# A change to a kernel

A Trainium2 kernel in Tile. Each change is traced through the code before it is run; then its result is given, and at the end why.

## The inputs

From the reference program:

~~~python
D_MODEL = 1024
BATCH = 1
SEQ = 1024
DEPTH = 2
GRID_W = 64
CTX_LEN = 256
HEAD_DIM = 64
BRANCH_W = D_MODEL // 2
MIX_W = 2 * BRANCH_W
NA_HEADS = BRANCH_W // HEAD_DIM
NA_WIN_ROWS = 8
NA_WIN_COLS = 16
GQA_HEADS = BRANCH_W // HEAD_DIM
GQA_KV_HEADS = 2
GQA_GROUP = GQA_HEADS // GQA_KV_HEADS
GQA_KV_W = GQA_KV_HEADS * HEAD_DIM
ROPE_THETA = 10000.0
ROPE_FREQS = HEAD_DIM // 4
Q_BLOCK = 128
RWKV_HEADS = BRANCH_W // HEAD_DIM
DECAY_LORA = 32
ICLR_LORA = 32
HY_WIDTH = BRANCH_W
HY_ORDER = 2
HY_POS_BANDS = 16
HY_POS_DIM = 1 + 2 * HY_POS_BANDS
HY_FILTER_HIDDEN = 64
HY_DECAY_TARGET = 1e-2
HY_FAST_DECAY_PCT = 0.3
HY_SLOW_DECAY_PCT = 1.5
NORM_EPS = 1e-6
RWKV_GN_EPS = 64e-5
N_ATTN_LAYERS = (DEPTH + 1) // 2
N_REC_LAYERS = DEPTH // 2
ATTN_SPLITS = (BRANCH_W, BRANCH_W, BRANCH_W, BRANCH_W, BRANCH_W, GQA_KV_W, GQA_KV_W, BRANCH_W)
ATTN_IN = 6 * BRANCH_W + 2 * GQA_KV_W
RWKV_SHIFT_W = 3 * BRANCH_W + 2 * DECAY_LORA + 2 * ICLR_LORA
~~~

The reference program's inputs, by name, type and shape:

~~~text
x: float32 [1, 1024, 1024]
c: float32 [1, 1024]
ctx: float32 [1, 256, 1024]
c_ctx: float32 [1024]
attn_norm: float32 [1, 1024]
attn_ada_w: float32 [1, 1024, 3072]
attn_ada_b: float32 [1, 3072]
attn_w_in: float32 [1, 1024, 3328]
na_rpb: float32 [1, 8, 15, 31]
gqa_q_gain: float32 [1, 64]
gqa_k_gain: float32 [1, 64]
attn_w_out: float32 [1, 1024, 1024]
rec_norm: float32 [1, 1024]
rec_ada_w: float32 [1, 1024, 3072]
rec_ada_b: float32 [1, 3072]
rec_w_in: float32 [1, 1024, 4224]
rwkv_mu: float32 [1, 1664]
rwkv_w0: float32 [1, 2, 512]
rwkv_w_up: float32 [1, 2, 32, 512]
rwkv_a0: float32 [1, 2, 512]
rwkv_a_up: float32 [1, 2, 32, 512]
rwkv_k_k: float32 [1, 512]
rwkv_k_a: float32 [1, 512]
rwkv_r_k: float32 [1, 8, 64]
rwkv_gn_w: float32 [1, 512]
rwkv_gn_b: float32 [1, 512]
hy_short: float32 [1, 3, 1536]
hy_w1: float32 [1, 33, 64]
hy_b1: float32 [1, 64]
hy_w2: float32 [1, 64, 64]
hy_b2: float32 [1, 64]
hy_w3: float32 [1, 64, 2048]
hy_b3: float32 [1, 2048]
hy_skip: float32 [1, 2, 512]
rec_w_out: float32 [1, 1024, 1024]
final_norm: float32 [1024]
~~~

## The kernel

This version passes the check below. Parts that the changes do not touch are left out, as marked.

~~~python
import math
from contextlib import ExitStack
from itertools import chain
import numpy as np
import concourse.bass as bass
import concourse.tile as tile
from concourse import mybir
F32 = mybir.dt.float32
F32R = mybir.dt.float32r
AF = mybir.ActivationFunctionType
ALU = mybir.AluOpType
AX = mybir.AxisListType
PSUM = bass.MemoryType.PSUM
DRAM = bass.MemoryType.DRAM
D = 1024
NL = 1024
NC_ = 256
NT = NL + NC_
KT = D // 128
BIG = 1.0e30
CHUNKS = [(0, 256), (256, 512), (768, 512)]
def constants():
# ... lines 23 to 36 left out
    cs, sn = np.cos(ang.astype(np.float64)), np.sin(ang.astype(np.float64))
# ... lines 38 to 42 left out
    for ty in range(2):
        for g in range(4):
            c0 = (0, 8, 24, 32)[g]
# ... lines 46 to 93 left out
    win = np.exp(-tn[:, None] * np.abs(dl)).astype(f32)
    order = (4 * np.arange(256).reshape(2, 1, 128) + np.arange(4).reshape(1, 4, 1)).reshape(-1)
    c["k_feats"] = np.ascontiguousarray(feats[order].T)
    c["k_win"] = win[order].reshape(8, 128, 512)
    c["k_ident2"] = np.concatenate([np.eye(64), np.eye(64)], 0).astype(np.float32)
    return c
COL0 = (0, 8, 24, 32)
STG, STP = 5, 4
FB = 2
PB = (1, 1, 1, 1, 1)
HPACE = [(2,1),(3,1),(4,0),(5,0),(8,1),(9,1),(6,2),(7,2),(10,1),(11,1),(12,1),(13,1),(14,0),(15,0)]
FG = (2, 1, 1, 1)
PACE = (5,3,3,3)
NX = 3
XA = 0
A4, B3 = (4, 5, 6, 7), (0, 1, 2)
PLAN = {b: [(b - 29, A4, False)] for b in range(29, 37)}
PLAN[35].append((0, B3, False))
PLAN[36].append((1, B3, False))
PLAN[37] = [(t, (0, 1, 2, 3), True) for t in (6, 7)]
PLAN[38] = [(t, (0, 1, 2, 3), True) for t in (4, 5)]
# ... lines 115 to 123 stand in the diff
    def evac(self, out, in_, w=(1, 1)):
        self.rr += 1
        if self.rr % (w[0] + w[1]) < w[0]:
            self.nc.vector.tensor_copy(out=out, in_=in_)
        else:
            self.nc.scalar.copy(out=out, in_=in_)
    def split(self, hi, lo, full, hi_eng="s", lo_eng="p"):
        nc = self.nc
        if hi_eng == "s":
            nc.scalar.copy(out=hi, in_=full)
        else:
            nc.vector.tensor_copy(out=hi, in_=full)
        e = nc.gpsimd if lo_eng == "p" else nc.vector
        e.tensor_tensor(out=lo, in0=full, in1=hi.bitcast(F32), op=ALU.subtract)
    def run(self):
        nc, tc, a = self.nc, self.tc, self.a
        with ExitStack() as st:
            self.dram = st.enter_context(tc.tile_pool(name="dram", bufs=1, space=DRAM))
            self.cp = st.enter_context(tc.tile_pool(name="const", bufs=1, reuse_waits="tile"))
            self.ident = self.cp.tile([128, 128], F32, name="ident")
            nc.sync.dma_start(out=self.ident, in_=a["k_ident"])
            self.eps = self.cp.tile([128, 1], F32, name="eps")
            nc.vector.memset(self.eps, 1e-6)
            with ExitStack() as l0:
                self.lp = l0.enter_context(tc.tile_pool(name="const0", bufs=1, reuse_waits="tile"))
# ... lines 149 to 152 left out
    def dt(self, shape, name, dt=F32):
        return self.dram.tile(shape, dt, name=name, tag=name)
# ... lines 155 to 161 left out
        ps = pp.tile([128, 512], F32, name="ps_cond", tag="t", bufs=3)
# ... lines 163 to 169 left out
    def ada_columns(self, w_ap, b_ap, g_ap, wp, wq, pp):
# ... lines 171 to 174 left out
        pt = pp.tile([128, 512], F32, name="ps_ac", tag="t", bufs=3)
# ... lines 176 to 180 left out
        def load(g):
            for kind in range(2):
# ... lines 183 to 188 left out
                c0 = kind * D + g * 256
# ... lines 190 to 194 left out
        for g in range(4):
# ... lines 196 to 198 left out
            for kind in range(2):
                for k in range(KT):
                    c0 = k % 4 * 32
                    nc.tensor.matmul(ps[c0:c0 + 32, kind * 256:kind * 256 + 256], self.condT[:, k, :], ws[g, kind][:, k, :],
                                     start=(k < 4), stop=(k >= 4), tile_position=(0, c0))
            rows = wp.tile([128, 512], F32, name="ac_rows", tag="ac_rows", bufs=1)
            self.evac(rows, ps)
            ps = pp.tile([128, 2, 2, 2], F32, name="ps_ac", tag="t", bufs=3)
            for kind in range(2):
                for f in range(2):
                    c0 = kind * 256 + f * 128
# ... lines 210 to 216 left out
    def norm_t(self, xt, tt, xT, wp, pp):
# ... lines 218 to 221 left out
        rs = wp.tile([128, 1], F32, name="nm_rs", tag="nm_rs", bufs=4)
        nc.scalar.activation(out=ss, in_=ss, func=AF.Sqrt, bias=self.eps, scale=1.0 / D)
        nc.vector.reciprocal(out=rs, in_=ss)
# ... lines 225 to 238 left out
        for k, ci, t0, n in cuts:
# ... lines 240 to 244 left out
        for k, ci, t0, n in cuts:
# ... lines 246 to 248 left out
    def norm_mod(self, xt, tt, mods, x, wp, pp):
        nc = self.nc
        ci = 1 if tt < 2 else 0
# ... lines 252 to 256 left out
        rs = wp.tile([128, 1], F32, name="nm_rs", tag="nm_rs", bufs=4)
        nc.vector.reciprocal(out=rs, in_=sd)
# ... lines 259 to 275 left out
    def wload(self):
        nc = self.nc
        w_ap, blocks, wp, raws, _ = self.wq
        if blocks:
            c0, n = blocks.pop(0)
            nk = w_ap.shape[0] // 128
# ... lines 282 to 284 left out
    def wsplit(self):
        w_ap, _, wp, raws, ready = self.wq
        if raws:
            raw, n = raws.pop(0)
            nk = w_ap.shape[0] // 128
# ... lines 290 to 299 left out
    def mm3(self, ps, ahi, alo, bhi, blo, nk=KT):
# ... lines 301 to 306 left out
    def gemm_fm(self, w, sub, x, pp, chunks=CHUNKS):
        hi, lo = w
        s = slice(sub * 128, (sub + 1) * 128)
        for t0, n in chunks:
# ... lines 311 to 316 left out
        ps = pp.tile([128, 512], F32, name="g_ps", tag="g", bufs=3)
# ... lines 318 to 320 left out
    def ada_later(self, jobs, wp, pp):
# ... lines 322 to 324 left out
        last = None
# ... lines 326 to 334 left out
        for w_ap, b_ap, blk, conds, dst in jobs:
            cs = slice(blk * 512, blk * 512 + 512)
# ... lines 337 to 348 left out
            last = acc, cs, b_ap, dst
        finish(*last)
    def layer0(self):
        nc, tc, a = self.nc, self.tc, self.a
        dt = self.dt
        self.G0 = dt([1024, NT], "G0")
        self.QS = {x: [dt([128, NT], f"q{x}{h}") for h in range(8)] for x in "ab"}
        self.KS = {"a": [dt([2, 64, NT], f"ka{h}") for h in range(8)],
                   "b": [dt([2, 64, NT], f"kb{h}") for h in range(2)]}
        self.VA = dt([NT, 512], "VA")
        self.VB = dt([NT, 128], "VB")
        self.M0 = dt([1024, NT], "M0")
        self.X1 = dt([NT, D], "X1")
        self.AD = [dt([2, 3072], f"AD{i}") for i in range(2)]
        with ExitStack() as st:
            xp = st.enter_context(tc.tile_pool(name="l0x", bufs=1, reuse_waits="tile"))
            xhi = xp.tile([128, KT, NT], F32R, name="xhi")
            xlo = []
            wq = st.enter_context(tc.tile_pool(name="g1w", bufs=1, reuse_waits="tile"))
            with ExitStack() as s3:
                wp = s3.enter_context(tc.tile_pool(name="adap", bufs=1, reuse_waits="tile"))
                pp = s3.enter_context(tc.tile_pool(name="adaps", bufs=2, space=PSUM, reuse_waits="tile"))
# ... lines 371 to 395 left out
    def gemm1(self, x, wp):
        nc, tc, a = self.nc, self.tc, self.a
        xa = lambda p, k, t0, n: x[1][k // 2][:, k % 2, t0:t0 + n] if p else x[0][:, k, t0:t0 + n]
        with ExitStack() as st:
            sp = st.enter_context(tc.tile_pool(name="g1s", bufs=1, reuse_waits="tile"))
            pp = st.enter_context(tc.tile_pool(name="g1p", bufs=2, space=PSUM, reuse_waits="tile"))
            gst = ExitStack()
            gp = gst.enter_context(tc.tile_pool(name="g1g", bufs=1, side="right", reuse_waits="tile"))
# ... lines 404 to 412 left out
            for nm, src, f in (("q", "gqa_q_gain", -0.125), ("k", "gqa_k_gain", 1.0)):
# ... lines 414 to 416 left out
                gain[nm] = sp.tile([128, 1], F32, name=f"gain{nm}")
# ... lines 418 to 438 left out
            def normed(w, sub, g, put, dst, b):
                hi = sp.tile([128, NT], F32R, name="hst", tag="hst", bufs=2)
                lo = sp.tile([128, NT], F32R, name="lst", tag="lst", bufs=2)
                for t0, n, ps in self.gemm_fm(w, sub, xa, pp):
# ... lines 443 to 449 left out
                    ri = sq
# ... lines 451 to 463 left out
            def plain(blk, f, put, dst):
                w = self.wnext()
                for sub in range(2):
                    hi = sp.tile([128, NT], F32R, name="hst", tag="hst", bufs=2)
                    lo = sp.tile([128, NT], F32R, name="lst", tag="lst", bufs=2)
                    for t0, n, ps in self.gemm_fm(w, sub, xa, pp):
# ... lines 470 to 477 left out
                        for h, l, src in views:
                            nc.scalar.activation(out=h, in_=src, func=AF.Copy, scale=f)
                            nc.vector.scalar_tensor_tensor(out=l, in0=src, scalar=f, in1=h.bitcast(F32),
                                                           op0=ALU.mult, op1=ALU.subtract)
                    put(dst, hi, lo, (blk % 2) * 2 + sub)
                    step(STP)
            fill = chain(self.bias_tables(),
# ... lines 485 to 487 left out
            def step(n):
                for _ in range(n):
                    next(fill, None)
            gates(11, 512)
            w = self.wnext()
            vf = sp.tile([128, NT], F32, name="vf", tag="gst", bufs=2)
            for t0, n, ps in self.gemm_fm(w, 1, xa, pp):
                self.evac(vf[:, t0:t0 + n], ps)
            vt = sp.tile([128, 10, 128], F32, name="vt", tag="gst", bufs=2)
            for t4 in range(0, 10, 4):
                m = min(4, 10 - t4)
                p3 = pp.tile([128, 4, 128], F32, name="v_t", tag="n", bufs=2)
                for q in range(m):
                    nc.tensor.transpose(p3[:, q, :], vf[:, (t4 + q) * 128:(t4 + q + 1) * 128], self.ident)
                nc.vector.tensor_copy(out=vt[:, t4:t4 + m, :], in_=p3[:, 0:m, :])
            nc.scalar.dma_start(out=self.VB.rearrange("(t p) f -> p t f", p=128), in_=vt)
            normed(w, 0, "k", to_k, self.KS["b"], 0)
            for i, blk in enumerate((8, 9)):
                gates((12, 6)[i], (768, 0)[i])
                w = self.wnext()
                for sub in range(2):
                    normed(w, sub, "q", to_q, self.QS["b"], i * 2 + sub)
            self.vectors(gp, pp)
            gst.close()
# ... lines 512 to 518 stand in the diff
                for tt in range(10):
                    ps = self.gemm_tm(w, 256, x, tt, pp)
                    vo = sp.tile([128, 256], F32, name="vo", tag="vo", bufs=3)
                    self.evac(vo, ps)
                    step(tt % 2)
                    nc.scalar.dma_start(out=self.VA[tt * 128:(tt + 1) * 128, i * 256:(i + 1) * 256], in_=vo)
            for blk in (2, 3):
                plain(blk, 1.0, to_k, self.KS["a"])
            for blk in (0, 1):
# ... lines 528 to 625 stand in the diff
        for g in range(4):
            for qc in range(16):
                off = COL0[g] - 16 * g - qc + 15 + 16
                with self.tc.issue_after(self.last_load.ins):
# ... lines 630 to 728 stand in the diff
            for z in (slice(0, 512), slice(512, 1024)):
                self.split(whi[:, k, z], wlo[:, k, z], raw[:, z])
        self.wo = whi, wlo
        self.m_pool = self.wo_stack.enter_context(self.tc.tile_pool(name="m_even", bufs=1, side="right", reuse_waits="tile"))
    def context_rows(self, pp):
        nc = self.nc
        whi, wlo = self.wo
        p = self.m_pool
        gate = p.tile([128, D], F32, name="mod2", tag="mod2", bufs=1)
        nc.sync.dma_start(out=gate, in_=self.AD[0][1, 2 * D:3 * D].partition_broadcast(128))
        self.xctx = []
        for tt in range(2):
            mh, ml = self.load_m(tt, p)
            xt = p.tile([128, D], F32, name=f"x_c{tt}")
            nc.sync.dma_start(out=xt, in_=self.xsrc(tt))
            self.xctx.append(xt)
            for h in range(2):
                cs = slice(h * 512, h * 512 + 512)
                ps = pp.tile([128, 512], F32, name="c_ps", tag="h")
                n = 0
                for x, w in ((mh, whi), (mh, wlo), (ml, whi)):
                    for k in range(KT):
                        nc.tensor.matmul(ps, x[:, k, :], w[:, k, cs], start=(n == 0), stop=(n == 23))
                        n += 1
                        if n % 6 == 0:
                            yield
                nc.vector.tensor_tensor(out=ps, in0=ps, in1=gate[:, cs], op=ALU.mult)
                nc.vector.tensor_tensor(out=xt[:, cs], in0=xt[:, cs], in1=ps, op=ALU.add)
    def load_m(self, tt, wp):
        nc = self.nc
        m = wp.tile([128, KT, 128], F32, name="m0", tag="xt", bufs=1)
# ... lines 760 to 764 left out
    def gemm2(self, x, wp, pp):
        nc, a = self.nc, self.a
        whi, wlo = self.wo
        for ci, tiles in ((1, range(2)), (0, range(2, 10))):
# ... lines 769 to 775 left out
            for tt in tiles:
# ... lines 777 to 779 left out
                else:
# ... lines 781 to 783 left out
                    for h in range(2):
                        cs = slice(h * 512, h * 512 + 512)
# ... lines 786 to 794 left out
    def layer1(self):
# ... lines 796 to 807 left out
        with ExitStack():
            with ExitStack() as s2:
                xp = s2.enter_context(tc.tile_pool(name="l1x", bufs=1, reuse_waits="tile"))
                xl = [xp.tile([128, KT, NL], F32R, name=f"xl{p}") for p in range(2)]
                cst = ExitStack()
                xp = cst.enter_context(tc.tile_pool(name="l1c", bufs=1, reuse_waits="tile"))
# ... lines 814 to 816 left out
                with ExitStack() as s3:
                    wp = s3.enter_context(tc.tile_pool(name="adap1", bufs=1, reuse_waits="tile"))
                    pp = s3.enter_context(tc.tile_pool(name="adaps1", bufs=2, space=PSUM, reuse_waits="tile"))
# ... lines 820 to 839 left out
        ps = pp.tile([128, 512], F32, name="ps_vec", tag="n", bufs=2)
# ... lines 841 to 845 left out
    def gemm3(self, x):
        nc, tc, a = self.nc, self.tc, self.a
        w_in = a["rec_w_in"]
        LAT = CHUNKS[1:]
        with ExitStack() as st:
            pp = st.enter_context(tc.tile_pool(name="g3p", bufs=2, space=PSUM, reuse_waits="tile"))
            wp = st.enter_context(tc.tile_pool(name="g3w", bufs=1, reuse_waits="tile"))
            hm = self.cp.tile([128, 13], F32, name="hm")
            om = self.cp.tile([128, 13], F32, name="om")
            m0 = self.vofs["rwkv_mu"]
# ... lines 856 to 873 left out
            fill = iter(())
# ... lines 875 to 910 left out
            def conv(w, b, g=None, zdst=None):
                _, ul = padded(w, 0, LAT)
# ... lines 913 to 924 left out
                fs = slice(q * 128, (q + 1) * 128)
# ... lines 926 to 958 left out
            sp = sh.enter_context(tc.tile_pool(name="g3s", bufs=1, reuse_waits="tile"))
            hst = ExitStack()
            hp = hst.enter_context(tc.tile_pool(name="hyw", bufs=1, side="right", reuse_waits="tile"))
            hpp = hst.enter_context(tc.tile_pool(name="hyp", bufs=1, side="right", space=PSUM, reuse_waits="tile"))
# ... lines 963 to 967 left out
            fill = self.hyena(hp, hpp, z)
# ... lines 969 to 982 left out
            rp = rst.enter_context(tc.tile_pool(name="g3r", bufs=1, side="right", reuse_waits="tile"))
            s1 = ExitStack()
            xp = s1.enter_context(tc.tile_pool(name="l1c2", bufs=1, reuse_waits="tile"))
# ... lines 986 to 988 left out
            sp = s1.enter_context(tc.tile_pool(name="g3s1", bufs=1, reuse_waits="tile"))
            mp = s1.enter_context(tc.tile_pool(name="g3m", bufs=1, space=PSUM, reuse_waits="tile"))
# ... lines 991 to 994 left out
            fill = self.rw_gates(rp, mp)
# ... lines 996 to 1007 left out
            sp = st.enter_context(tc.tile_pool(name="g3s2", bufs=1, reuse_waits="tile"))
# ... lines 1009 to 1014 left out
    def rw_init(self):
        nc, tc, a = self.nc, self.tc, self.a
        self.fst = ExitStack()
        self.ep = self.fst.enter_context(tc.tile_pool(name="rwe", bufs=5, side="right", reuse_waits="tile"))
        self.fpst = ExitStack()
        fp = self.fp = self.fpst.enter_context(tc.tile_pool(name="rwf", bufs=2, side="right", reuse_waits="tile"))
        self.pst = ExitStack()
        self.rpa = self.pst.enter_context(tc.tile_pool(name="rwpa", bufs=1, side="right", space=PSUM, reuse_waits="tile"))
# ... lines 1023 to 1025 left out
        C = self.C = {}
# ... lines 1027 to 1065 left out
    def rw_keys(self, j, o, sp, pp):
        nc = self.nc
        kk = sp.tile([128, NT], F32, name="kk", tag="kk", bufs=2)
        for t0, n in CHUNKS:
# ... lines 1070 to 1079 left out
        rows = slice(j * 128, j * 128 + 128)
# ... lines 1081 to 1130 left out
    def rwkv(self):
        nc, tc, a = self.nc, self.tc, self.a
        with ExitStack() as st:
            kp = st.enter_context(tc.tile_pool(name="rwk", bufs=1, reuse_waits="tile"))
            pp = st.enter_context(tc.tile_pool(name="rwp", bufs=1, space=PSUM, reuse_waits="tile"))
            wp = st.enter_context(tc.tile_pool(name="rww", bufs=2, reuse_waits="tile"))
# ... lines 1137 to 1144 left out
            C["LO"].append([kp.tile([128, 4, 128], F32, name=f"LO1{i}") for i in range(5)])
# ... lines 1146 to 1206 left out
        return (self.rpa if tag in "fs" else self.rpb).tile(shape, F32, name=name, tag=tag, bufs=bufs)
# ... lines 1208 to 1214 left out
    def rw_front(self, F, q, wp, bufs):
# ... lines 1216 to 1220 left out
        rows = slice(j * 128, j * 128 + 128)
# ... lines 1222 to 1235 left out
        ps = self.rps([128, 2, 256], "cs_ps", *tags[0])
# ... lines 1237 to 1250 left out
        kv, kf = v3(kk[:, 0]), v3(kk[:, 1])
# ... lines 1252 to 1272 left out
        mask = C["gm"][:, d, :]
        W = 128 if lat else 64
        for h in range(2):
# ... lines 1276 to 1289 left out
            for c in range(2):
                s0, t0 = (0, 32) if d == 0 else (32, 0)
# ... lines 1292 to 1298 left out
        ps = self.rps([128, 4, 128], "bk_ps", *tags[2])
        for ci in range(4):
# ... lines 1301 to 1304 left out
        ps = self.rps([128, 4, 128], "rh_ps", *tags[3])
# ... lines 1306 to 1341 left out
    def rw_solve(self, F, q, n):
# ... lines 1343 to 1346 left out
        rows = slice(F["j"] * 128, F["j"] * 128 + 128)
# ... lines 1348 to 1355 left out
        ps = prod(xt, R, "y_ps")
        Z = wp.tile([128, 4, 128], F32, name="Z", bufs=1)
        nc.scalar.copy(out=Z, in_=ps)
        ps = prod(LO, Z, "z_ps")
        nc.vector.tensor_tensor(out=R, in0=R, in1=ps, op=ALU.subtract)
        ps = prod(xt, R, "w_ps")
# ... lines 1362 to 1367 left out
    def rw_trans(self, F, q):
# ... lines 1369 to 1374 left out
        ps = self.rps([128, 2, 512], "ph_ps", "p", PB[1])[:, :, 0:256].rearrange("p c (k i t) -> p c k i t", k=2, i=2)
        for i in range(2):
            for h in range(2):
                zo = slice(64 * h, 64 * h + 64)
                for k in ((1, 0) if lat else (1,)):
                    for c in range(2):
                        z = slice(64 * c, 64 * c + 64)
                        rhs = BT[z, 2 * i + c, zo] if k else gm[z, h, 2 * i + c, :]
                        nc.tensor.matmul(ps[zo, c, k, i, :], At[z, 2 * h + i, :], rhs, start=True, stop=True,
                                         tile_position=(64 * c, 64 * h))
# ... lines 1385 to 1388 left out
    def rw_scan(self, F, q, Y):
# ... lines 1390 to 1398 left out
        for ci in (range(4) if d == 0 else range(3, -1, -1)):
# ... lines 1400 to 1410 left out
            if lat:
# ... lines 1412 to 1417 left out
                for h, zo in heads:
                    nc.tensor.matmul(yp[zc, i, zo], gm[:, h, ci, :], UV[:, i, c, h, :], start=False, stop=(h == 1),
                                     tile_position=(0, 64 * c))
# ... lines 1421 to 1426 left out
    def rw_bonus(self, j, q):
        nc, C, wp = self.nc, self.C, self.wp
        rows, tok = slice(j * 128, j * 128 + 128), slice(q * 256, q * 256 + 256)
# ... lines 1430 to 1442 left out
        ps = self.rps([128, 256], "bo_ps", "r", PB[4])
# ... lines 1444 to 1446 left out
    def rw_readout(self, j, q, Y, vg):
# ... lines 1448 to 1462 left out
        rs = wp.tile([128, 4], F32, name="grs")
# ... lines 1464 to 1470 left out
        ps = self.rps([128, 2, 128], "yt_ps", "r", PB[4])
# ... lines 1472 to 1482 left out
        m = [wp.tile([128, 256], F32R, name="m1", tag="m1", bufs=3) for _ in range(2)]
# ... lines 1484 to 1498 left out
    def dft(self, mats, kc, zc, zs, wp, pp, out, W=512, done=None):
# ... lines 1500 to 1533 left out
    def hyena_hidden(self, pp):
        nc, tc, a = self.nc, self.tc, self.a
        self.h2 = self.lp.tile([65, NL], F32, name="hh2")
        with ExitStack() as st:
            kp = st.enter_context(tc.tile_pool(name="hkh", bufs=1, side="right", reuse_waits="tile"))
# ... lines 1539 to 1557 left out
    def hyena_kernels(self, pp):
# ... lines 1559 to 1561 left out
        with ExitStack() as st:
            kp = st.enter_context(tc.tile_pool(name="hkk", bufs=1, side="right", reuse_waits="tile"))
# ... lines 1564 to 1587 left out
                        win = wp.tile([128, W], F32, name="win", tag="hwin", bufs=2)
# ... lines 1589 to 1616 left out
                                hs[0] = wp.tile([128, 2, W], F32, name="hs", tag="hs", bufs=2)
# ... lines 1618 to 1662 left out
                    hs = wp.tile([128, 2, W], F32, name="hs", tag="hs" + t, bufs=2)
# ... lines 1664 to 1716 left out
class Final:
    def __init__(self, k, st):
        self.k, self.nc, self.tc, self.a = k, k.nc, k.tc, k.a
        self.p = st.enter_context(self.tc.tile_pool(name="fw", bufs=1, side="right", reuse_waits="tile"))
        self.ssq = k.ep.tile([128, 8, 2], F32, name="fssq", bufs=1)
        self.w, self.x2, self.nm = {}, {}, 0
        k.m3 = {}
        self.cs = [slice(512 * h, 512 * h + 512) for h in range(2)]
    def take(self, pool, tag, dt=F32R, shape=(128, 512)):
        return pool.tile(list(shape), dt, name="f" + tag, tag=tag,
                         bufs=1 if tag in "LX" else 5 if pool is self.k.ep else 7)
# ... lines 1728 to 1772 left out
        rs = self.k.ep.tile([128, 1], F32, name="frs", tag="frs", bufs=3)
# ... lines 1774 to 1782 left out
    def after(self, b):
        nc, k, take = self.nc, self.k, self.take
        ep, wp = k.ep, k.wp
        four = lambda f: [[f(i, h) for h in range(2)] for i in range(2)]
        if b == 28:
            self.raws = [take(wp, "gm", F32) for _ in range(2)]
            self.gate1 = [take(ep, t, F32) for t in ("AKR", "BT")]
            for h in range(2):
                nc.sync.dma_start(out=self.gate1[h], in_=k.AD[1][0, 2 * D + 512 * h:2 * D + 512 * h + 512].partition_broadcast(128))
            self.fm = [take(ep, t) for t in ("R", "gm")]
            for n in range(4, 8):
                self.weights(n, four(lambda i, h: self.p.tile([128, 512], F32R, name=f"fw{n}{i}{h}")))
        if 28 < b < 36:
            self.resid(b - 29, [take(wp, t, F32) for t in ("AKR", "BT")])
        if b == 31:
            self.fm += [take(wp, "R") for _ in range(4)]
        if b == 33:
            lx = [take(ep, t, F32R, (128, D)) for t in "LX"]
            self.weights(0, four(lambda i, h: take(ep, "LO0")))
            self.weights(1, [[t[:, z] for z in self.cs] for t in lx])
        if b == 34:
            self.weights(2, four(lambda i, h: take(wp, "gm")))
            self.weights(3, [[take(wp, "gm"), take(wp, "R")], [take(wp, "R"), take(ep, "LO0")]])
        if b == 36:
            self.resid(7, [take(ep, t, F32) for t in ("AKR", "BT")])
            k.m3[4] = take(ep, "R", F32R, (128, 2, 256))
        if b == 37:
            for q, t in ((3, "R"), (2, "AKR"), (1, "BT")):
                k.m3[q] = take(ep, t, F32R, (128, 2, 256))
            self.fn = [take(ep, t, F32) for t in ("R", "gm")]
            for h in range(2):
                nc.sync.dma_start(out=self.fn[h], in_=self.a["final_norm"][self.cs[h]].partition_broadcast(128))
        for t, ks, last in PLAN.get(b, ()):
            self.project(t, ks, last)
# ... lines 1817 to 1822 left out
        elif n not in ("c", "c_ctx", "final_norm", "gqa_q_gain", "gqa_k_gain"):
# ... lines 1824 to 1843 left out
~~~

## The check

Each version is built for the chip and then run in the instruction-level simulator with its race detector on. The run must end, and the outputs must be finite and agree with the reference within bounds. A version can fail by a data race, a semaphore race, a deadlock, NaN or inf, wrong values, a read of memory that it has not written, or a refusal by the build. The simulator fills memory that was never written with NaN and refuses most reads of bytes that still belong to an earlier tile. Tile gives a tile its slot at its first write; tiles of one tag take their slots in the order in which the code first writes them, while other ready work may be reordered; a deadlock over slots is found when the kernel is built.

## Change 1, to the kernel above

~~~diff
--- before.py
+++ after.py
@@ -115,9 +115,25 @@
 PLAN[39] = [(t, (0, 1, 2, 3), True) for t in (2, 3)]
 PLAN[40] = [(t, (3,), True) for t in (0, 1)]
 INVS = (0,2,5)
+class Ordered:
+    def __init__(self, nc, tc):
+        self.pe, self.tc, self.on = nc.tensor, tc, False
+    def keep(self, ins):
+        if self.on:
+            self.tc.keep_in_program_order(ins)
+        return ins
+    def matmul(self, *args, **kw):
+        return self.keep(self.pe.matmul(*args, **kw))
+    def transpose(self, *args, **kw):
+        return self.keep(self.pe.transpose(*args, **kw))
+class Core:
+    def __init__(self, nc, tc):
+        self.nc, self.tensor = nc, Ordered(nc, tc)
+    def __getattr__(self, name):
+        return getattr(self.nc, name)
 class K:
     def __init__(self, nc, tc, a, stop=None):
-        self.nc, self.tc, self.a = nc, tc, a
+        self.nc, self.tc, self.a = Core(nc, tc), tc, a
         self.stop = stop
         self.wo = None
         self.rr = 0
@@ -512,7 +528,8 @@
             self.hyena_hidden(pp)
             self.qk0 = ExitStack()
             p = self.qk0.enter_context(tc.tile_pool(name="qk0", bufs=1, side="right", reuse_waits="tile"))
-            self.first = self.load_k(p, self.KS["b"][0], 2), [self.load_q(p, self.QS["b"][hh], 2) for hh in range(2)]
+            self.first = (self.load_k(p, self.KS["b"][0], 1),
+                          [[self.load_q(p, self.QS["b"][hh], t0, n, f"q{n}", 2) for hh in range(2)] for t0, n in CHUNKS[:2]])
             gates(7, 256)
             for i, blk in enumerate((4, 5)):
                 w = self.wnext()
@@ -528,98 +545,145 @@
                 plain(blk, -0.125, to_q, self.QS["a"])
             for _ in fill:
                 pass
-    def load_q(self, pool, qs, bufs=4):
-        q = pool.tile([128, NT], F32R, name="q", tag="q", bufs=bufs)
-        self.nc.sync.dma_start(out=q.bitcast(F32), in_=qs)
+    def load_q(self, pool, qs, t0, n, tag="q", bufs=6):
+        q = pool.tile([128, 2, n], F32R, name="q", tag=tag, bufs=bufs)
+        for part in range(2):
+            for h in range(2):
+                self.nc.sync.dma_start(out=q[64 * h:64 * h + 64, part].bitcast(F32), in_=qs[64 * part:64 * part + 64, t0:t0 + n])
         return q
     def load_k(self, pool, ks, bufs=4):
-        nc = self.nc
-        k = []
+        k = pool.tile([128, NT], F32R, name="k", tag="k", bufs=bufs)
+        self.nc.sync.dma_start(out=k.bitcast(F32), in_=ks.rearrange("a d t -> (a d) t"))
+        return k
+    def qk(self, ps, q, k):
         for part in range(2):
-            t = pool.tile([128, NT], F32R, name="k", tag="k", bufs=bufs)
-            for h in range(2):
-                nc.sync.dma_start(out=t[64 * h:64 * h + 64, :].bitcast(F32), in_=ks[part])
-            k.append(t)
-        return k
-    def qk(self, ps, q, k, ks):
-        self.nc.tensor.matmul(ps, q, k[0][ks], start=True, stop=False)
-        self.nc.tensor.matmul(ps, q, k[1][ks], start=False, stop=True)
-    def probs_t(self, p, nch, pool, pp):
-        nc = self.nc
-        pt = pool.tile([128, nch, 128], F32, name="pt", tag="pt", bufs=3)
-        for c4 in range(0, nch, 4):
-            m = min(4, nch - c4)
-            ps = pp.tile([128, 4, 128], F32, name="pt_ps", tag="t", bufs=2)
-            for c in range(m):
-                nc.tensor.transpose(ps[:, c, :], p[:, (c4 + c) * 128:(c4 + c + 1) * 128], self.ident)
-            self.evac(pt[:, c4:c4 + m, :], ps[:, 0:m, :], w=(1, 2))
-        return pt
-    def dense(self, q, k, nk, pool, pp, rs, hh):
-        nc = self.nc
-        p = pool.tile([128, nk], F32, name="p", tag="p", bufs=3)
-        mn = None
-        for s0 in range(0, nk, 512):
-            n = min(512, nk - s0)
-            ps = pp.tile([128, 512], F32, name="s_ps", tag="s", bufs=3)
-            self.qk(ps[:, 0:n], q, k, (slice(None), slice(s0, s0 + n)))
-            nm = pool.tile([128, 1], F32, name="mn", tag="mn", bufs=8)
-            nc.vector.tensor_scalar(out=p[:, s0:s0 + n], in0=ps[:, 0:n], scalar1=1.0, scalar2=mn, op0=ALU.mult,
-                                    op1=ALU.min, accum_out=nm)
-            mn = nm
-        nc.scalar.activation(out=p[:, 0:nk], in_=p[:, 0:nk], func=AF.Exp, bias=mn, scale=-1.0,
-                             accum_out=rs[:, hh:hh + 1])
-        return self.probs_t(p, nk // 128, pool, pp)
-    def pv_pair(self, v, pts, rs, out, g, pool, pp):
-        nc = self.nc
-        o = pp.tile([128, 128], F32, name="o_ps", tag="o", bufs=1)
-        nch = len(v)
-        for c in range(nch):
-            for hh in range(2):
-                nc.tensor.matmul(o[64 * hh:64 * hh + 64, :], v[c][hh], pts[hh][:, c, :], start=(c == 0),
-                                 stop=(c == nch - 1), tile_position=(0, 64 * hh))
-        ri = pool.tile([128, 2], F32, name="ri", tag="ri", bufs=4)
-        nc.vector.reciprocal(out=ri, in_=rs)
-        rb = pp.tile([128, 128], F32, name="rb_ps", tag="t", bufs=2)
-        for hh in range(2):
-            nc.tensor.matmul(rb[64 * hh:64 * hh + 64, :], ri[:, hh:hh + 1].to_broadcast([128, 64]), self.ident,
-                             start=True, stop=True, tile_position=(0, 64 * hh))
-        t = pool.tile([128, 128], F32, name="fin", tag="fin", bufs=2)
-        z = (lambda x: x.rearrange("p (r c) -> p r c", c=out.shape[2])) if len(out.shape) == 3 else (lambda x: x)
-        nc.vector.tensor_tensor(out=z(t), in0=z(rb), in1=g, op=ALU.mult)
-        nc.vector.tensor_tensor(out=out, in0=z(o), in1=z(t), op=ALU.mult)
+            self.nc.tensor.matmul(ps, q[part], k, start=(part == 0), stop=(part == 1))
     def attention(self):
         nc, tc = self.nc, self.tc
         with ExitStack() as st:
-            pool = st.enter_context(tc.tile_pool(name="atp", bufs=1, reuse_waits="tile"))
-            pp = st.enter_context(tc.tile_pool(name="atps", bufs=2, space=PSUM, reuse_waits="tile"))
-            self.attn_b(pool, pp)
-            self.qk0.close()
-            self.attn_a(pool, pp, self.hyena_kernels(pp))
+            self.pool = st.enter_context(tc.tile_pool(name="atp", bufs=1, reuse_waits="tile"))
+            self.ap = st.enter_context(tc.tile_pool(name="atps", bufs=2, space=PSUM, reuse_waits="tile"))
+            self.fill = iter(())
+            nc.tensor.on = True
+            prev = None
+            for u in chain(self.units_b(), self.units_a()):
+                self.mix(u["s"], prev)
+                prev = u
+            self.mix([], prev)
+            for _ in self.fill:
+                pass
+            nc.tensor.on = False
             self.m_first = self.load_m(2, self.m_pool)
-    def attn_b(self, pool, pp):
-        nc = self.nc
-        vb = pool.tile([128, 10, 128], F32, name="vb", tag="vw", bufs=1)
-        nc.sync.dma_start(out=vb, in_=self.VB.rearrange("(t p) f -> p t f", p=128))
+    def mix(self, s, prev):
+        t, steps = (prev["t"], prev["steps"]) if prev else ([], 0)
+        for i in range(max(len(s), len(t))):
+            if i < len(t):
+                t[i]()
+            if i < len(s):
+                s[i]()
+            if i == 1 and steps > 1:
+                next(self.fill, None)
+        for _ in range(steps - 1 if steps > 1 else steps):
+            next(self.fill, None)
+        if prev:
+            prev["o"]()
+    def softmax(self, p, mn, rs):
+        self.nc.scalar.activation(out=p, in_=p, func=AF.Exp, bias=mn, scale=-1.0, accum_out=rs)
+    def min_of(self, p, ps, mn):
+        nm = self.pool.tile([128, 1], F32, name="mn", tag="mn", bufs=8)
+        self.nc.vector.tensor_scalar(out=p, in0=ps, scalar1=1.0, scalar2=mn, op0=ALU.mult, op1=ALU.min, accum_out=nm)
+        return nm
+    def flips(self, pt, p, c0, n):
+        ps = self.ap.tile([128, 4, 128], F32, name="pt_ps", tag="t", bufs=2)
+        for c in range(n):
+            self.nc.tensor.transpose(ps[:, c, :], p[:, (c0 + c) * 128:(c0 + c + 1) * 128], self.ident)
+        self.evac(pt[:, c0:c0 + n, :], ps[:, 0:n, :], w=(1, 2))
+    def unit(self, s, v, pt, rs, out, g, steps, after=None):
+        nc, pool, pp = self.nc, self.pool, self.ap
+        groups, block = pt
+        def fin():
+            o = pp.tile([128, 128], F32, name="o_ps", tag="o", bufs=1)
+            vs = v()
+            nch = len(vs)
+            for c in range(nch):
+                for hh in range(2):
+                    nc.tensor.matmul(o[64 * hh:64 * hh + 64, :], vs[c][hh], block(hh, c), start=(c == 0),
+                                     stop=(c == nch - 1), tile_position=(0, 64 * hh))
+            ri = pool.tile([128, 2], F32, name="ri", tag="ri", bufs=4)
+            nc.vector.reciprocal(out=ri, in_=rs)
+            rb = pp.tile([128, 128], F32, name="rb_ps", tag="t", bufs=2)
+            for hh in range(2):
+                nc.tensor.matmul(rb[64 * hh:64 * hh + 64, :], ri[:, hh:hh + 1].to_broadcast([128, 64]), self.ident,
+                                 start=True, stop=True, tile_position=(0, 64 * hh))
+            t = pool.tile([128, 128], F32, name="fin", tag="fin", bufs=2)
+            z = (lambda x: x.rearrange("p (r c) -> p r c", c=out.shape[2])) if len(out.shape) == 3 else (lambda x: x)
+            nc.vector.tensor_tensor(out=z(t), in0=z(rb), in1=g, op=ALU.mult)
+            nc.vector.tensor_tensor(out=out, in0=z(o), in1=z(t), op=ALU.mult)
+            if after:
+                after()
+        return {"s": s, "t": groups, "o": fin, "steps": steps}
+    def dense_unit(self, q, k, nk, v, out, g, steps, after):
+        pool = self.pool
+        rs = pool.tile([128, 2], F32, name="rs", tag="rs", bufs=6)
+        both = nk <= 512
+        st = {}
+        def score(hh, s0, n):
+            if s0 == 0 and not (both and hh):
+                st["p", hh] = pool.tile([128, 2 * nk if both else nk], F32, name="p", tag="p", bufs=3)
+                if both:
+                    st["p", 1] = st["p", 0]
+            p = st["p", hh][:, hh * nk if both else 0:][:, 0:nk]
+            ps = self.ap.tile([128, 512], F32, name="s_ps", tag="s", bufs=3)
+            self.qk(ps[:, 0:n], q[hh], k[hh][:, s0:s0 + n])
+            st["m", hh] = self.min_of(p[:, s0:s0 + n], ps[:, 0:n], st.get(("m", hh)))
+            if s0 + n == nk:
+                self.softmax(p, st["m", hh], rs[:, hh:hh + 1])
+        nb = nk // 128
+        def flip(hh, c0, n):
+            if c0 == 0:
+                st["t", hh] = pool.tile([128, 2 * nb if both else nb, 128], F32, name="pt", tag="pt", bufs=3)
+            self.flips(st["t", hh], st["p", hh], c0, n)
+        s = [lambda hh=hh, s0=s0: score(hh, s0, min(512, nk - s0)) for hh in range(2) for s0 in range(0, nk, 512)]
+        if both:
+            t = [lambda c0=c0: flip(0, c0, min(4, 2 * nb - c0)) for c0 in range(0, 2 * nb, 4)]
+            block = lambda hh, c: st["t", 0][:, hh * nb + c, :]
+        else:
+            t = [lambda hh=hh, c0=c0: flip(hh, c0, min(4, nb - c0)) for hh in range(2) for c0 in range(0, nb, 4)]
+            block = lambda hh, c: st["t", hh][:, c, :]
+        return self.unit(s, lambda: v, (t, block), rs, out, g, steps, after)
+    def units_b(self):
+        nc, pool = self.nc, self.pool
+        vb = []
+        for i, (c0, n) in enumerate(((0, 4), (4, 4), (8, 2))):
+            t = pool.tile([128, 4, 128], F32, name=f"vb{i}", tag=f"vw{i}", bufs=1)
+            nc.sync.dma_start(out=t[:, 0:n], in_=self.VB[c0 * 128:(c0 + n) * 128].rearrange("(t p) f -> p t f", p=128))
+            vb += [t[:, c] for c in range(n)]
         for j in range(4):
             kv = j // 2
             if j == 0:
-                ks, q = self.first
-            else:
-                if j == 2:
-                    ks = self.load_k(pool, self.KS["b"][kv])
-                q = [self.load_q(pool, self.QS["b"][2 * j + hh]) for hh in range(2)]
-            g = pool.tile([128, NT], F32, name="g", tag="g", bufs=2)
-            nc.sync.dma_start(out=g, in_=self.G0[512 + j * 128:640 + j * 128, :])
-            v = [[vb[:, c, kv * 64:kv * 64 + 64]] * 2 for c in range(10)]
-            for t0, n in CHUNKS:
+                k = self.first[0]
+            elif j < 3:
+                k = self.load_k(pool, self.KS["b"][kv])
+            if j == 1:
+                self.qk0.close()
+                self.fill = self.hyena_kernels(self.ap)
+            v = [[vb[c][:, kv * 64:kv * 64 + 64]] * 2 for c in range(10)]
+            for ci, (t0, n) in enumerate(CHUNKS):
+                if j == 0 and ci < 2:
+                    q = self.first[1][ci]
+                else:
+                    q = [self.load_q(pool, self.QS["b"][2 * j + hh], t0, n) for hh in range(2)]
+                g = pool.tile([128, n], F32, name="g", tag="g", bufs=3)
+                rows = slice(512 + j * 128, 640 + j * 128)
+                nc.sync.dma_start(out=g, in_=self.G0[rows, t0:t0 + n])
                 nch = 2 if t0 == 0 else 10
                 m = pool.tile([128, 512], F32, name="mst", tag="mst", bufs=2)
                 for slot in range(n // 128):
-                    qs = slice(t0 + slot * 128, t0 + slot * 128 + 128)
-                    rs = pool.tile([128, 2], F32, name="rs", tag="rs", bufs=4)
-                    pts = [self.dense(q[hh][:, qs], ks, nch * 128, pool, pp, rs, hh) for hh in range(2)]
-                    self.pv_pair(v[:nch], pts, rs, m[:, slot * 128:slot * 128 + 128], g[:, qs], pool, pp)
-                nc.sync.dma_start(out=self.M0[512 + j * 128:640 + j * 128, t0:t0 + n], in_=m[:, 0:n])
+                    z = slice(slot * 128, slot * 128 + 128)
+                    last = (slot + 1) * 128 == n
+                    put = (lambda m=m, n=n, rows=rows, t0=t0: nc.sync.dma_start(out=self.M0[rows, t0:t0 + n], in_=m[:, 0:n])) if last else None
+                    yield self.dense_unit([[q[hh][:, p, z] for p in range(2)] for hh in range(2)], [k, k], nch * 128,
+                                          v[:nch], m[:, z], g[:, z], 1 if j else 0, put)
     def bias_tables(self):
         nc, a = self.nc, self.a
         tg = self.TG = self.dt([8, 64, 23, 32], "TG")
@@ -630,99 +694,94 @@
                     nc.sync.dma_start(out=tg[:, g * 16 + qc], in_=a["na_rpb"][:, :, off:off + 32])
                 if qc % 4 == 3:
                     yield
-    def attn_a(self, pool, pp, fill):
-        nc, a = self.nc, self.a
+    def units_a(self):
+        nc, a, pool = self.nc, self.a, self.pool
         va = self.VA[256:NT, :].rearrange("(rc r c) f -> r c rc f", r=4, c=64)
         for j in range(4):
             if j == 3:
-                for _ in fill:
-                    pass
-                if not self.wo:
-                    self.load_wo(pool)
-                fill = self.context_rows(pp)
-            q, k, g = [], [], None
-            for hh in range(2):
-                q.append(self.load_q(pool, self.QS["a"][2 * j + hh]))
-                k.append(self.load_k(pool, self.KS["a"][2 * j + hh]))
-            g = pool.tile([128, NT], F32, name="g", tag="g", bufs=2)
-            nc.sync.dma_start(out=g, in_=self.G0[j * 128:j * 128 + 128, :])
+                self.fill = self.context_rows(self.ap)
             fs = slice(j * 128, j * 128 + 128)
             hs = [slice(hh * 64, hh * 64 + 64) for hh in range(2)]
-            vc = pool.tile([128, 2, 128], F32, name="vc", tag="vc", bufs=2)
-            nc.sync.dma_start(out=vc, in_=self.VA[0:256, fs].rearrange("(t p) f -> p t f", p=128))
-            vw = pool.tile([128, 4, 4, 128], F32, name="vw", tag="vw", bufs=1)
-            for gi in range(4):
-                for r in range(4):
-                    nc.sync.dma_start(out=vw[32 * r:32 * r + 32, gi], in_=va[r, COL0[gi]:COL0[gi] + 32, :, fs])
-            m = pool.tile([128, 512], F32, name="mst", tag="mst", bufs=2)
-            for slot in range(2):
-                qs = slice(slot * 128, slot * 128 + 128)
-                rs = pool.tile([128, 2], F32, name="rs", tag="rs", bufs=4)
-                pts = [self.dense(q[hh][:, qs], k[hh], 256, pool, pp, rs, hh) for hh in range(2)]
-                self.pv_pair([[vc[:, c, hs[hh]] for hh in range(2)] for c in range(2)], pts, rs, m[:, qs], g[:, qs], pool, pp)
-            nc.sync.dma_start(out=self.M0[fs, 0:256], in_=m[:, 0:256])
-            for ty in range(2):
-                t0 = NC_ + ty * 512
-                mask = pool.tile([128, 4, 384], F32, name="namask", tag="namask", bufs=1)
-                nc.sync.dma_start(out=mask, in_=a["k_namask"][4 * ty:4 * ty + 4].rearrange("b p k -> p b k"))
+            k = [self.load_k(pool, self.KS["a"][2 * j + hh]) for hh in range(2)]
+            for ci, (t0, n) in enumerate(CHUNKS):
+                ty = ci - 1
+                q = [self.load_q(pool, self.QS["a"][2 * j + hh], t0, n) for hh in range(2)]
+                g = pool.tile([128, n], F32, name="g", tag="g", bufs=3)
+                nc.sync.dma_start(out=g, in_=self.G0[fs, t0:t0 + n])
                 m = pool.tile([128, 512], F32, name="mst", tag="mst", bufs=2)
+                put = lambda m=m, n=n, t0=t0, fs=fs: nc.sync.dma_start(out=self.M0[fs, t0:t0 + n], in_=m[:, 0:n])
+                if ci == 0:
+                    vc = pool.tile([128, 2, 128], F32, name="vc", tag="vc", bufs=2)
+                    nc.sync.dma_start(out=vc, in_=self.VA[0:256, fs].rearrange("(t p) f -> p t f", p=128))
+                    cv = [[vc[:, c, hs[hh]] for hh in range(2)] for c in range(2)]
+                    for slot in range(2):
+                        z = slice(slot * 128, slot * 128 + 128)
+                        yield self.dense_unit([[q[hh][:, p, z] for p in range(2)] for hh in range(2)], k, 256, cv,
+                                              m[:, z], g[:, z], 1 if j < 3 else 0, put if slot else None)
+                    vw = []
+                    for gi in range(4):
+                        t = pool.tile([128, 4, 128], F32, name=f"vw{gi}", tag=f"vw{gi}", bufs=1)
+                        for r in range(4):
+                            nc.sync.dma_start(out=t[32 * r:32 * r + 32], in_=va[r, COL0[gi]:COL0[gi] + 32, :, fs])
+                        vw.append(t)
+                    continue
                 mv = m.rearrange("p (r c) -> p r c", c=64)
-                gv = g[:, t0:t0 + 512].rearrange("p (r c) -> p r c", c=64)
+                gv = g.rearrange("p (r c) -> p r c", c=64)
                 for gi in range(4):
-                    rs = pool.tile([128, 2], F32, name="rs", tag="rs", bufs=4)
-                    pts = []
-                    for hh in range(2):
-                        tt = pool.tile([128, 12, 32], F32, name="tt", tag="tt", bufs=4)
-                        m0 = 4 - 4 * ty
-                        t0_ = self.TG[2 * j + hh, 16 * gi, m0, :]
-                        win = bass.AP(tensor=t0_.tensor, offset=t0_.offset, ap=[[32, 8], [23 * 32, 16], [1, 384]])
-                        nc.sync.dma_start(out=tt.rearrange("p m k -> p (m k)"), in_=win)
-                        pts.append(self.na_block(q[hh], k[hh], tt, mask[:, gi, :], ty, gi, pool, pp, rs, hh))
-                    v = [[vw[:, gi, ty + c, hs[hh]] for hh in range(2)] for c in range(3)]
-                    v += [[vc[:, c, hs[hh]] for hh in range(2)] for c in range(2)]
+                    if (j, ty, gi) == (2, 0, 3):
+                        for _ in self.fill:
+                            pass
+                        self.load_wo(pool)
                     cs = slice(16 * gi, 16 * gi + 16)
-                    self.pv_pair(v, pts, rs, mv[:, ::-1, cs], gv[:, ::-1, cs], pool, pp)
-                    if j < 3:
-                        for _ in range(4):
-                            next(fill, None)
-                        if (j, ty, gi) == (2, 0, 2):
-                            for _ in fill:
-                                pass
-                            self.load_wo(pool)
-                    else:
-                        for _ in range((0, 0, 2, 2, 3, 3, 3, 3)[ty * 4 + gi]):
-                            next(fill, None)
-                nc.sync.dma_start(out=self.M0[fs, t0:t0 + 512], in_=m)
-        for _ in fill:
-            pass
-    def na_block(self, q, k, tt, mask, ty, gi, pool, pp, rs, hh):
-        nc = self.nc
-        bias = pool.tile([128, 384], F32, name="bias", tag="bias", bufs=3)
-        nc.gpsimd.tensor_tensor(out=bias, in0=mask, in1=tt.rearrange("p m c -> p (m c)"), op=ALU.subtract)
-        q0 = NC_ + ty * 512 + gi * 128
-        qv = q[:, q0:q0 + 128]
-        kv = [x[:, NC_:].rearrange("p (r c) -> p r c", c=64) for x in k]
-        p = pool.tile([128, 640], F32, name="pn", tag="p", bufs=3)
-        ps = pp.tile([128, 512], F32, name="s_ps", tag="s", bufs=3)
-        self.qk(ps[:, 0:256], qv, k, (slice(None), slice(0, 256)))
-        m1 = pool.tile([128, 1], F32, name="mn", tag="mn", bufs=8)
-        nc.vector.tensor_scalar(out=p[:, 384:640], in0=ps[:, 0:256], scalar1=1.0, scalar2=None, op0=ALU.mult, op1=ALU.min,
-                                accum_out=m1)
-        ps = pp.tile([128, 512], F32, name="s_ps", tag="s", bufs=3)
-        self.qk(ps[:, 0:384].rearrange("p (r c) -> p r c", c=32), qv, kv,
-                (slice(None), slice(4 * ty, 4 * ty + 12), slice(COL0[gi], COL0[gi] + 32)))
-        mn = pool.tile([128, 1], F32, name="mn", tag="mn", bufs=8)
-        nc.vector.tensor_tensor_reduce(out=p[:, 0:384], in0=ps[:, 0:384], in1=bias, scale=1.0, scalar=m1,
-                                       op0=ALU.add, op1=ALU.min, accum_out=mn)
-        nc.scalar.activation(out=p, in_=p, func=AF.Exp, bias=mn, scale=-1.0, accum_out=rs[:, hh:hh + 1])
-        return self.probs_t(p, 5, pool, pp)
+                    v = [[vw[gi][:, ty + c, hs[hh]] for hh in range(2)] for c in range(3)] + cv
+                    steps = (0, 0, 2, 2, 3, 3, 3, 3)[ty * 4 + gi] if j == 3 else 2
+                    z = slice(gi * 128, gi * 128 + 128)
+                    yield self.window_unit([[q[hh][:, p, z] for p in range(2)] for hh in range(2)], k, j, ty, gi, v,
+                                           mv[:, ::-1, cs], gv[:, ::-1, cs], steps, put if gi == 3 else None)
+    def window_unit(self, q, k, j, ty, gi, v, out, g, steps, after):
+        nc, pool, a = self.nc, self.pool, self.a
+        rs = pool.tile([128, 2], F32, name="rs", tag="rs", bufs=6)
+        mask = pool.tile([128, 384], F32, name="namask", tag="namask", bufs=4)
+        nc.sync.dma_start(out=mask, in_=a["k_namask"][4 * ty + gi])
+        bias = []
+        for hh in range(2):
+            tt = pool.tile([128, 384], F32, name="tt", tag="tt", bufs=4)
+            m0 = 4 - 4 * ty
+            t0_ = self.TG[2 * j + hh, 16 * gi, m0, :]
+            win = bass.AP(tensor=t0_.tensor, offset=t0_.offset, ap=[[32, 8], [23 * 32, 16], [1, 384]])
+            nc.sync.dma_start(out=tt, in_=win)
+            b = pool.tile([128, 384], F32, name="bias", tag="bias", bufs=3)
+            nc.gpsimd.tensor_tensor(out=b, in0=mask, in1=tt, op=ALU.subtract)
+            bias.append(b)
+        st = {}
+        def near(hh):
+            ps = self.ap.tile([128, 512], F32, name="s_ps", tag="s", bufs=3)
+            kv = k[hh][:, NC_:].rearrange("p (r c) -> p r c", c=64)[:, 4 * ty:4 * ty + 12, COL0[gi]:COL0[gi] + 32]
+            self.qk(ps[:, 0:384].rearrange("p (r c) -> p r c", c=32), q[hh], kv)
+            st["m", hh] = pool.tile([128, 1], F32, name="mn", tag="mn", bufs=8)
+            nc.vector.tensor_tensor_reduce(out=st["p"][:, hh, 0:384], in0=ps[:, 0:384], in1=bias[hh], scale=1.0, scalar=st["c", hh],
+                                           op0=ALU.add, op1=ALU.min, accum_out=st["m", hh])
+            self.softmax(st["p"][:, hh], st["m", hh], rs[:, hh:hh + 1])
+        def ctx(hh):
+            if hh == 0:
+                st["p"] = pool.tile([128, 2, 640], F32, name="pn", tag="p", bufs=3)
+            ps = self.ap.tile([128, 512], F32, name="s_ps", tag="s", bufs=3)
+            self.qk(ps[:, 0:256], q[hh], k[hh][:, 0:256])
+            st["c", hh] = self.min_of(st["p"][:, hh, 384:640], ps[:, 0:256], None)
+        def flip(c0, n):
+            if c0 == 0:
+                st["t"] = pool.tile([128, 10, 128], F32, name="pt", tag="pt", bufs=3)
+            self.flips(st["t"], st["p"].rearrange("p h k -> p (h k)"), c0, n)
+        s = [lambda f=f, hh=hh: f(hh) for hh in range(2) for f in (ctx, near)]
+        t = [lambda c0=c0, n=n: flip(c0, n) for c0, n in ((0, 4), (4, 4), (8, 2))]
+        return self.unit(s, lambda: v, (t, lambda hh, c: st["t"][:, 5 * hh + c, :]), rs, out, g, steps, after)
     def load_wo(self, pool):
         nc, a = self.nc, self.a
         self.wo_stack = ExitStack()
         p = self.wo_stack.enter_context(self.tc.tile_pool(name="wo", bufs=1, side="right", reuse_waits="tile"))
         whi = p.tile([128, KT, D], F32R, name="wo_hi")
         wlo = p.tile([128, KT, D], F32R, name="wo_lo")
-        raws = [pool.tile([128, NT], F32R, name="q", tag="q", bufs=4).bitcast(F32) for _ in range(2)]
+        raws = [pool.tile([128, D], F32R, name="q", tag="q", bufs=6).bitcast(F32) for _ in range(2)]
         for k in range(KT):
             raw = raws[k % 2]
             nc.sync.dma_start(out=raw[:, 0:D], in_=a["attn_w_out"][k * 128:(k + 1) * 128, :])
~~~

### Trace

1. Hunks, in order.
 - `Ordered`/`Core`: `nc.tensor` is wrapped. `matmul` and `transpose` are pinned to program order while `on` is true.
 - `self.first`: pool `qk0` now holds one K tile and Q tiles under tags `q256` and `q512`, with bufs 2.
 - `load_q`, `load_k`, `qk`: the hi/lo layout moves from K to Q. Tag `q` has 6 slots and tag `k` has 4.
 - `attention`, `mix`, `unit`, `dense_unit`, `units_b`: a one-unit software pipeline over tags `p`, `pt`, `s`, `t`, `o`, `mn`, `rs`, `g`, `mst` and `vw0..2`.
 - `units_a`, `window_unit`: the windowed branch, tags `vw0..3`, `namask`, `tt`, `bias`, and `self.fill` switched to `context_rows` at `j == 3`.
 - `load_wo`: the raw tiles become `[128, D]` in tag `q`.

2. Wrapper. `Core.__getattr__` forwards every other engine. `Ordered` offers only `matmul` and `transpose`, and every printed TensorE call is one of these. The behaviour of `keep_in_program_order` is not printed, so nothing rests on it.

3. Q/K algebra. Before, q had rows (hi, lo) and each K tile repeated one part. Now `q[64 * h:64 * h + 64, part]` takes `qs[64 * part:64 * part + 64, ...]`, and K becomes `(a d) t`. The matmul for part 0 gives qhi·khi + qhi·klo, and part 1 gives qlo·khi + qlo·klo. That is the same four-product sum. Every byte of q is written by the four DMAs (2 parts × 2 halves), so the layout closes.

4. Space. `qk0` went from 4 × 5120 = 20480 bytes to 5120 + 2 × 2048 + 2 × 4096 = 17408. In `atp`, q changes from 20480 to 24576 and g from 10240 to 6144, which cancel. `namask` stays at 6144 (4 × 1536) and the `vw` tags stay at 8192 in all. Two extra `rs` slots cost only a few bytes. PSUM tags s 3, t 2, o 1 are unchanged.

5. Closing `qk0` early. Does any read of `self.first` follow `self.qk0.close()`? The close runs when the generator resumes for j = 1. By then `mix` has emitted all scores of the last j = 0 unit. The remaining t and o parts read p, pt, vb and g, all from `atp`. j = 1 loads K again through `elif j < 3`. No late read exists.

6. Slots under pinned PE order. With nk = 1280 a unit has six scores and six flips, and p has 3 slots. The previous unit holds two. At i = 0 the new unit takes the third. At i = 0, 1, 2 the flips of the old hh = 0 finish, and at i = 3 the hh = 1 score takes that freed slot. The order `t[i]()` before `s[i]()` satisfies this. pt needs two of three, and `prev["o"]()` reads them before the next unit's flips. q has two live plus two raw tiles at `load_wo`, of six. g has two live of three.

 `vw{gi}` with one slot: the loads follow the two context units of the new j, and the first of those mixes already emitted the last old `fin`. `vb` in `vw0..2` ends likewise, in the mix with the first unit of `units_a`. vc has two live of two. Straight program order therefore always finds a slot among these tags.

7. Indexing. For nk = 256 one p tile of 512 columns carries both heads; `flip(0, 0, 4)` covers it and block `hh * nb + c` picks 0..3. For a window unit, p is `[128, 2, 640]`, with near at 0:384 and context at 384:640. Flips of 4, 4 and 2 give blocks `5 * hh + c`, and v lists three window blocks and then two context blocks. The order matches. `ctx` precedes `near` per head, so `st["c", hh]` is set before use. `put` binds m, n, t0 and the rows by default arguments. These close.

8. The filler generator. `self.fill` is hyena_kernels from j = 1 of `units_b`; those j = 0 units carry steps 0, so the old empty iterator is not advanced wrongly. At `(j, ty, gi) == (2, 0, 3)` it is drained and `load_wo(self.pool)` runs, so `self.wo` and `m_pool` exist before j = 3. Units (2, 0, 3) to (2, 1, 3) have steps 2, and their calls up to this point meet an exhausted generator, where `next(self.fill, None)` returns at once.

9. The switch at j = 3. Question: who advances `context_rows` first, and has M0 been written by then? After unit (2, 1, 3) is yielded and its scores are mixed, the generator resumes with j = 3 and executes `self.fill = self.context_rows(self.ap)`. It loads k, q, g and vc and yields the context unit for slot 0. `attention` then calls `self.mix(u["s"], prev)`, where prev is still unit (2, 1, 3).

 Its steps are `... if j == 3 else 2`, hence 2. In `mix`, `len(s)` = 2 and `len(t)` = 3, so i = 1 is reached, and `if i == 1 and steps > 1: next(self.fill, None)` looks up `self.fill` now. It is the new generator.

 The first `next` runs `context_rows` through the gate load and `self.load_m(0, p)`, and on into six matmuls; a second `next` after the loop runs six more.

10. What `load_m(0, ...)` reads. It fills `m0`, shape `[128, KT, 128]`, from tokens 0..127. KT = 8 row blocks make all 1024 rows of the mixed activations. Lines 760 to 764 are left out, but `context_rows` multiplies `x[:, k, :]` by the weights for every k in range(KT), so block 3 is needed.

 Block 3, rows 384:512 and columns 0:256, has one writer: `put` for j = 3, ci = 0, issued by the `fin` of slot 1. That fin comes only in the mix of the first j = 3 window unit, two mixes later. Blocks 0 to 2 and 4 to 7 are already written. In the old code the context `M0` store stood before any `next(fill, None)` of j = 3, so the source order was right.

11. Can Tile repair the order? Tile derives dependencies from traced accesses. At the trace of this DMA no write of those M0 bytes exists. The later store becomes a write after the read and must wait for it. So the early read is fixed on every schedule. Since it is a dependency and not an unordered pair, no race is reported, and since the read waits for nothing later, no deadlock follows.

12. What the read gives. M0 is a DRAM tile, and no other tile owned these bytes. They were never written, and the simulator fills such memory with NaN. If the NaN passed into `mh` and `ml`, the k = 3 matmuls, which contract over all 128 of those rows, would make every element of `c_ps` NaN; the gate multiply and the residual add would then put it into `xt`, the context rows.

13. Weighing. Layout, slots, `qk0` and space close. The fault that is certain is the one-unit lag: the filler is swapped at generation time while the lagging unit of j = 2 still owes two steps. `context_rows` reads M0 rows 384:512 before they exist. NaN on the way is the expected form; a report as an unwritten read is the nearest alternative, and finite wrong values would need DRAM that is not NaN-filled.

Verdict before the run: it produces NaN or inf (chance of passing: 4 in 100).

### Result

The version produced NaN or inf.

~~~text
NonfiniteError: M0_96 has 16384 nan elements, 12.5%
~~~

## Trying a fix

Steps 9 to 12 found it. The 16384 nan elements of `M0_96` are 128 × 128, one block of the `[128, KT, 128]` read: 12.5% of 131072. A repair must keep `context_rows` from advancing before slot 1's `put`; moving the switch past both context units does so and keeps the pipeline.

~~~diff
--- before.py
+++ after.py
@@ -699,6 +699,4 @@
         va = self.VA[256:NT, :].rearrange("(rc r c) f -> r c rc f", r=4, c=64)
         for j in range(4):
-            if j == 3:
-                self.fill = self.context_rows(self.ap)
             fs = slice(j * 128, j * 128 + 128)
             hs = [slice(hh * 64, hh * 64 + 64) for hh in range(2)]
@@ -719,4 +717,6 @@
                         yield self.dense_unit([[q[hh][:, p, z] for p in range(2)] for hh in range(2)], k, 256, cv,
                                               m[:, z], g[:, z], 1 if j < 3 else 0, put if slot else None)
+                    if j == 3:
+                        self.fill = self.context_rows(self.ap)
                     vw = []
                     for gi in range(4):
~~~

The two steps owed by the last `j == 2` unit now meet the exhausted generator. Both context units and the first two window units of `j == 3` carry 0 steps, so the first advance follows slot 1's `put`. The 16 steps of the windows match the 16 yields of `context_rows`. No tile or space total changes. The remaining risk is a fault in later code that the NaN hid, such as a race or wrong values. Chance of passing: 88 in 100.

The patched version passed the check.

The passing run confirms that `context_rows`, started behind both context units of `j == 3`, no longer reads unwritten rows of M0; the patched version was not run on a chip. The patch cures the fault and keeps the pipeline; it gives up only the two early advances. Its safety still rests on 0 steps for slot 1's unit, because the switch itself comes before that unit's `put` is traced.

## Why change 1 failed

The deciding rule is Tile's tracking of dependencies in traced order: a read of M0 can wait only for a store traced before it. Before the change, the M0 store of `j == 3`, tokens 0 to 255, stood in the source ahead of every `next(fill, None)` that advanced `context_rows`. A chip would be harmed too: the same order would multiply whatever DRAM held by the weights. That is not run.

The trace in hindsight. The verdict was right. Step 9 decided it: `mix` looks up `self.fill` while the lagging j = 2 unit still has two steps, and step 10 named the unwritten rows.

The result settles the doubt of step 13 whether DRAM is filled with NaN, and bears out step 11 in that neither a race nor a deadlock was reported first. The message names M0, so the spread into `c_ps` and `xt` in step 12 was not shown. Step 10 rested on the left-out body of `load_m`, which it said; the 12.5% supports it. Step 2 left `keep_in_program_order` open; the patched version keeps the wrapper.

To carry over. When a change delays each unit's output by one pipeline stage, check every background generator that reads those outputs: it may be advanced, by a delayed unit's steps or otherwise, before the delayed stores that it reads have been traced.
